# Final RMS norm of the last column range: folding one half's column sum over four partition strips, with constant selector tables and a spread-back matmul

A Trainium2 kernel in raw Bass, reviewed for correctness before it was run.

## The reference

~~~python
import math
import jax, jax.numpy as jnp
from jax import lax
import numpy as np
D_MODEL = 1024
BATCH = 1
SEQ = 2048
DEPTH = 1
DEC_BATCH = 1
DEC_SEQ = 32
PAST_LEN = 512
CHUNK = 64
N_META = 16
D_LRU = 1024
LRU_HEADS = 8
LRU_BLOCK = D_LRU // LRU_HEADS
LRU_C = 8.0
CONV_W = 4
D_POOL = 1024
POOL_WINDOWS = (2, 4, 8, 16)
POOL_GROUPS = len(POOL_WINDOWS)
POOL_GROUP = D_POOL // POOL_GROUPS
POOL_MAX = 16
D_FF = ((8 * D_MODEL // 3 + 255) // 256) * 256
D_IN = D_LRU + D_POOL + 2 * D_MODEL
EPS = 1e-6
kernel_name = 'hawk_pool_hybrid_stream_step'
def _rmsnorm(x, g):
    x32 = x.astype(jnp.float32)
    y = x32 * lax.rsqrt(jnp.mean(x32 * x32, axis=-1, keepdims=True) + EPS)
    return (y * g.astype(jnp.float32)).astype(x.dtype)
def _causal_conv(x, prev, w, b):
    T = x.shape[1]
    xe = jnp.concatenate([prev, x], axis=1)
    y = b + w[0] * xe[:, 0:T]
    for k in range(1, CONV_W):
        y = y + w[k] * xe[:, k:k + T]
    return y, xe[:, -(CONV_W - 1):]
def _lin_combine(left, right):
    a_l, b_l = left
    a_r, b_r = right
    return a_l * a_r, a_r * b_l + b_r
def _rg_lru(x, pos, h0, w_r, b_r, w_i, b_i, lam):
    B, T, C = x.shape
    xh = x.reshape(B, T, LRU_HEADS, LRU_BLOCK)
    r = jax.nn.sigmoid(jnp.einsum('bthi,hij->bthj', xh, w_r).reshape(B, T, C) + b_r)
    i = jax.nn.sigmoid(jnp.einsum('bthi,hij->bthj', xh, w_i).reshape(B, T, C) + b_i)
    log_a = LRU_C * r.astype(jnp.float32) * jax.nn.log_sigmoid(lam.astype(jnp.float32))
    a = jnp.exp(log_a)
    mult = jnp.sqrt(-jnp.expm1(2.0 * log_a))
    mult = jnp.where((pos == 0)[None, :, None], 1.0, mult)
    bt = mult * (i * x).astype(jnp.float32)
    bt = bt.at[:, 0].add(a[:, 0] * h0.astype(jnp.float32))
    _, h = lax.associative_scan(_lin_combine, (a, bt), axis=1)
    return h.astype(x.dtype), h[:, -1].astype(x.dtype)
def _pool_mix(x, pos, prev, w_g, scale):
    B, T, C = x.shape
    P = POOL_MAX - 1
    xe_raw = jnp.concatenate([prev, x], axis=1)
    xe = xe_raw.astype(jnp.float32)
    cs = jnp.cumsum(xe, axis=1)
    cs = jnp.concatenate([jnp.zeros_like(cs[:, :1]), cs], axis=1)
    outs = []
    for g, w in enumerate(POOL_WINDOWS):
        lo, hi = g * POOL_GROUP, (g + 1) * POOL_GROUP
        s = cs[:, P + 1:P + 1 + T, lo:hi] - cs[:, P + 1 - w:P + 1 - w + T, lo:hi]
        cnt = jnp.minimum(w, pos + 1).astype(jnp.float32)[None, :, None]
        outs.append(s / cnt)
    pooled = jnp.concatenate(outs, axis=-1)
    d = (pooled - xe[:, P:]).astype(x.dtype).reshape(B, T, POOL_GROUPS, POOL_GROUP)
    y = jnp.einsum('btgi,gij->btgj', d, w_g).reshape(B, T, C) * scale
    return y, xe_raw[:, -P:]
def _mixer(xn, pos, conv_prev, h0, pool_prev, w_in, conv_w, conv_b, w_r, b_r, w_i, b_i,
           lam, pool_w, pool_scale, w_br_a, w_br_b, w_out):
    proj = xn @ w_in
    x_a, x_b, g_a, g_b = jnp.split(proj, [D_LRU, D_LRU + D_POOL, D_LRU + D_POOL + D_MODEL], axis=-1)
    c_a, conv_state = _causal_conv(x_a, conv_prev, conv_w, conv_b)
    y_a, h_last = _rg_lru(c_a, pos, h0, w_r, b_r, w_i, b_i, lam)
    y_b, pool_state = _pool_mix(x_b, pos, pool_prev, pool_w, pool_scale)
    merged = jax.nn.sigmoid(g_a) * (y_a @ w_br_a) + jax.nn.sigmoid(g_b) * (y_b @ w_br_b)
    return merged @ w_out, conv_state, h_last, pool_state
def _swiglu(xn, w_gu, w_down):
    gu = xn @ w_gu
    g, u = jnp.split(gu, [D_FF], axis=-1)
    return (jax.nn.silu(g) * u) @ w_down
def setup_inputs(seed: int = 0) -> dict:
    key = jax.random.key(seed)
    ks = jax.random.split(key, 26)
    f32 = jnp.float32
    nrm = lambda k, s, sc: jax.random.normal(k, s, f32) * sc
    u = jax.random.uniform(ks[10], (DEPTH, D_LRU), f32, 0.9, 0.999)
    a_base = u ** (1.0 / LRU_C)
    lam = jnp.log(a_base) - jnp.log1p(-a_base)
    return {
        'x_prompt': nrm(ks[0], (BATCH, SEQ, D_MODEL), 1.0),
        'x_sample': nrm(ks[1], (DEC_BATCH, DEC_SEQ, D_MODEL), 1.0),
        'state_conv': nrm(ks[2], (DEPTH, DEC_BATCH, CONV_W - 1, D_LRU), 1.0),
        'state_lru': nrm(ks[3], (DEPTH, DEC_BATCH, D_LRU), 0.5),
        'state_pool': nrm(ks[4], (DEPTH, DEC_BATCH, POOL_MAX - 1, D_POOL), 1.0),
        'meta_tokens': nrm(ks[5], (N_META, D_MODEL), 1.0),
        'norm1_g': 1.0 + nrm(ks[6], (DEPTH, D_MODEL), 0.05),
        'w_in': nrm(ks[7], (DEPTH, D_MODEL, D_IN), D_MODEL ** -0.5),
        'conv_w': nrm(ks[8], (DEPTH, CONV_W, D_LRU), CONV_W ** -0.5),
        'conv_b': nrm(ks[9], (DEPTH, D_LRU), 0.01),
        'lam': lam,
        'w_r': nrm(ks[11], (DEPTH, LRU_HEADS, LRU_BLOCK, LRU_BLOCK), LRU_BLOCK ** -0.5),
        'b_r': nrm(ks[12], (DEPTH, D_LRU), 0.01),
        'w_i': nrm(ks[13], (DEPTH, LRU_HEADS, LRU_BLOCK, LRU_BLOCK), LRU_BLOCK ** -0.5),
        'b_i': nrm(ks[14], (DEPTH, D_LRU), 0.01),
        'pool_w': nrm(ks[15], (DEPTH, POOL_GROUPS, POOL_GROUP, POOL_GROUP), POOL_GROUP ** -0.5),
        'pool_scale': 1.0 + nrm(ks[16], (DEPTH, D_POOL), 0.05),
        'w_br_a': nrm(ks[17], (DEPTH, D_LRU, D_MODEL), D_LRU ** -0.5),
        'w_br_b': nrm(ks[18], (DEPTH, D_POOL, D_MODEL), D_POOL ** -0.5),
        'w_out': nrm(ks[19], (DEPTH, D_MODEL, D_MODEL), D_MODEL ** -0.5),
        'norm2_g': 1.0 + nrm(ks[20], (DEPTH, D_MODEL), 0.05),
        'w_gu': nrm(ks[21], (DEPTH, D_MODEL, 2 * D_FF), D_MODEL ** -0.5),
        'w_down': nrm(ks[22], (DEPTH, D_FF, D_MODEL), D_FF ** -0.5),
        'final_g': 1.0 + nrm(ks[23], (D_MODEL,), 0.05),
    }
def reference(x_prompt, x_sample, state_conv, state_lru, state_pool, meta_tokens,
              norm1_g, w_in, conv_w, conv_b, lam, w_r, b_r, w_i, b_i, pool_w, pool_scale,
              w_br_a, w_br_b, w_out, norm2_g, w_gu, w_down, final_g):
    B = x_prompt.shape[0]
    meta = jnp.broadcast_to(meta_tokens[None].astype(x_prompt.dtype), (B, N_META, D_MODEL))
    xp = jnp.concatenate([meta, x_prompt], axis=1)
    xs = x_sample
    Tp, Ts = xp.shape[1], xs.shape[1]
    pos_p = jnp.arange(Tp, dtype=jnp.int32)
    pos_s = PAST_LEN + jnp.arange(Ts, dtype=jnp.int32)
    zconv = jnp.zeros((B, CONV_W - 1, D_LRU), xp.dtype)
    zh = jnp.zeros((B, D_LRU), xp.dtype)
    zpool = jnp.zeros((B, POOL_MAX - 1, D_POOL), xp.dtype)
    cp_l, hp_l, pp_l, cs_l, hs_l, ps_l = [], [], [], [], [], []
    for l in range(DEPTH):
        lw = (w_in[l], conv_w[l], conv_b[l], w_r[l], b_r[l], w_i[l], b_i[l], lam[l],
              pool_w[l], pool_scale[l], w_br_a[l], w_br_b[l], w_out[l])
        mp, c_p, h_p, p_p = _mixer(_rmsnorm(xp, norm1_g[l]), pos_p, zconv, zh, zpool, *lw)
        ms, c_s, h_s, p_s = _mixer(_rmsnorm(xs, norm1_g[l]), pos_s, state_conv[l], state_lru[l],
                                   state_pool[l], *lw)
        xp = xp + mp
        xs = xs + ms
        xp = xp + _swiglu(_rmsnorm(xp, norm2_g[l]), w_gu[l], w_down[l])
        xs = xs + _swiglu(_rmsnorm(xs, norm2_g[l]), w_gu[l], w_down[l])
        cp_l.append(c_p); hp_l.append(h_p); pp_l.append(p_p)
        cs_l.append(c_s); hs_l.append(h_s); ps_l.append(p_s)
    y_prompt = _rmsnorm(xp, final_g)[:, N_META:]
    y_sample = _rmsnorm(xs, final_g)
    return (y_prompt, y_sample, jnp.stack(cp_l), jnp.stack(hp_l), jnp.stack(pp_l),
            jnp.stack(cs_l), jnp.stack(hs_l), jnp.stack(ps_l))
_drawn_inputs = setup_inputs
def setup_inputs(seed=0):
    import zlib
    import numpy as np
    out = dict(_drawn_inputs(seed))
    spreads = {}
    factors = {'b_r': 24.251, 'b_i': 8.0}
    for name, (base, spread) in spreads.items():
        noise = np.random.default_rng([zlib.crc32(name.encode()), seed]).standard_normal(out[name].shape)
        drawn = base * np.exp(spread * noise) if base else spread * noise
        out[name] = __import__('jax').numpy.asarray(drawn.astype(out[name].dtype))
    for name, factor in factors.items():
        out[name] = (out[name] * factor).astype(out[name].dtype)
    return out
~~~

## The kernel before

This version passed the check below.

Parts that the change does not touch are left out, as marked.

~~~python
import itertools
import numpy as np
import concourse.bass as bass
from concourse import mybir
from contextlib import ExitStack
P = 128
D = 1024
KT = D // P
SEQ, META, DEC = 2048, 16, 32
NB = 5
SB = 2
PT = (432, 416, 384, 416, 416)
BW = (432, 416, 416, 416, 416)
LO = (META, 0, 0, 0, 0)
OFF = (0, 432, 848, 1264, 1680)
COLS = 2096
OUT = 2080
W = 432
LW = 416
CH, PH = 3, 15
WINDOWS = (2, 4, 8, 16)
TW = PH + W
FF = 2816
FT = FF // P
PAIRS = FT // 2
EPS = 1e-6
LRU_C = 8.0
RING = 3
RAW = 3
XR = 4
NT = 3
TH = (348, 346, 346)
TO = (0, 696, 1388)
HW = 348
PROD = (1, 2, 6, 5, 7, 3, 4)
ROLE = {1: 0, 6: 0, 7: 0, 4: 0, 2: 1, 5: 2, 3: 2}
OPENS = (1, 5, 2)
ENDS = (4, 3, 2)
COMBO = {1: 0, 3: 1, 5: 2, 7: 3, 6: 4, 2: 5, 4: 6}
PLAIN = {1: 0, 2: 1, 4: 3}
SUMMED = {6: 0, 3: 1, 7: 2, 5: 3}
GROUPS = ((0, 1), (2, 3), (4, 5), (6, 7), (8, 9, 10))
LASTG = len(GROUPS) - 1
GCOL = (0, 1024, 2048, 3072, 4096)
NCH = 3 * PAIRS
CHUNKS = (0, 8, 8, 9, 8)
EARLY = (("xa", 4), ("xa", 7), ("h", 1), ("h", 2), ("h", 3))
PREPARE = {b: EARLY + ((("a", 1), ("a", 4), ("a", 7)) if b == NB - 1 else (("a", 4), ("b", 1), ("b", 4), ("b", 7))) for b in range(1, NB)}
G1, CW0, CB, BR, BI, LAM, PSC, G2, GF = 0, 1, 5, 6, 7, 8, 9, 10, 11
NCST = 12
S_CP, S_CS, S_HP, S_HS, S_PP, S_PS, NST = 0, 3, 6, 7, 8, 23, 38
LATE = ((), (), (), (0, 1), (3,), (4,), (5,), (6,))
THEN = ((), (), (), (2,), (), (), (), ())
QUAD = ((0, 1, 2), (3, 4, 5))
GA = ((1, 2, 3), (4, 5, 6, 7))
GBP = ((0,), (1, 2), (3,), (4, 5))
# ... lines 57 to 82 left out
    out += [("o", b, m) for m in range(KT)]
    return out
def ffn_steps():
    out = [("gu", 0)]
    for g, pairs in enumerate(GROUPS):
        out += [("gu", p) for p in range(2 * g + 1, min(2 * g + 3, PAIRS))]
        out.append(("dn", g))
    return out
STEPS = ffn_steps()
LAST_STEPS = ((0, 0), (0, 1), (3, 0), (3, 1), (2, 0), (2, 1), (4, 0), (4, 1), (5, 0), (5, 1), (1, 0), (6, 0), (1, 1), (6, 1))
TAIL = (4, 5, 1, 6)
HALF_SUM = ((6, 0), (6, 1))
def dn_steps(s, g):
    if s == NT - 1 and g == LASTG:
        return tuple((k, mp) for k, mp in LAST_STEPS)
    return tuple((k, mp) for k in range(7) for mp in range(2))
def place():
    names, banks, needs, r, cleared = [], [], [], 0, [0] * 4
    for b in range(NB):
        for name in mixer_order(b):
            names.append(name)
            banks.append(r)
            needs.append(banks[:-1].count(r))
            r = (r + 1) % 8
    age = [((r + 1) // 2 + q) % 4 for q in range(4)]
# ... lines 108 to 129 left out
ORDER, BANKS, NEEDS = place()
JOB = {name: n for n, name in enumerate(ORDER)}
BANK = dict(zip(ORDER, BANKS))
NEED = dict(zip(ORDER, NEEDS))
MIXED = [BANKS[:JOB[("gu", 0, 0, 0, 0, 0)]].count(q) for q in range(8)]
# ... lines 135 to 151 left out
SLOTS = slot_order()
SLOT = {name: n for n, name in enumerate(SLOTS)}
NS = len(SLOTS)
STORED = [name for name in SLOTS if len(name) == 3 and name[1] == 1 and name[0] != "b"] + [("w", 0, j) for j in range(KT)]
RAWS = {(s, i): n for n, (s, _, i) in enumerate(STORED)}
NSIDE = 4 * NB + 4
NORM_ORDER = (0, 4, 1, 5, 2, 6, 3, 7)
FINISH = {(1, 2): (0,), (1, 3): (1,), (1, 4): (2,), (1, 5): (3,), (2, 0): (4, 5), (2, 1): (6, 7)}
CORDER = (0, 5, 1, 4, 2, 3, 6)
CFROM = {0: 11, 5: 11, 1: 11, 4: 11, 2: 3, 3: 7, 6: 11}
DIFFS = ("T1", "T3", "T2", "T4")
BESIDE_B = {1: (0,), 3: (5,), 5: (1,)}
BESIDE_O = {2: ("T1", "T3"), 3: ("T2",), 4: (4,), 5: (2,), 6: (3,)}
BESIDE_GU = {1: (0,), 4: (5,)}
BESIDE_DN = {1: (1,), 3: ("T1",), 4: ("T3",), 5: ("T2",), 6: (4,), 7: (2,), 8: (3,)}
# ... lines 167 to 178 left out
LANDED = [16 * (n // 4 + 1) for n in range(NS)]
NARROW = SLOT[("b", NB - 1, 0)]
# ... lines 181 to 192 left out
PLACE, PREV = places(16, RING, True)
RELEASE = list(itertools.accumulate(PREV, max))
RAW_PLACE, RAW_PREV = places(12, RAW, False)
RAW_RELEASE = list(itertools.accumulate(RAW_PREV, max))
# ... lines 197 to 218 left out
def build(nc, dx, dwm, dws, dcst, dfix, dst0, graw, draw, dy, dst, fused, sgu, sdn, x1s, ys):
    f32 = mybir.dt.float32
    f32r = mybir.dt.float32r
    ALU = mybir.AluOpType
    ACT = mybir.ActivationFunctionType
    MUL, ADD, SUB = ALU.mult, ALU.add, ALU.subtract
    base = -(-nc.sbuf_base // 64) * 64
    ctx = ExitStack()
    with ctx:
        def sem(name):
            return ctx.enter_context(nc.semaphore(name))
# ... lines 230 to 252 left out
        state = at(m0 + 53760, "state", [P, KT, NST])
        sums = at(m0 + 54976, "sums", [P, 2, LW], f32r)
        main = at(m0 + 61248, "main", [P, KT, LW])
        sq, tot = at(m0 + 74560, "sq", [P, 2, W]), at(m0 + 78016, "tot", [P, W])
        rstd2 = at(m0 + 80736, "rstd_n2", [P, LW])
        xres = at(m0, "xres", [P, KT, W])
        pbuf = at(m0, "pbuf", [P, 2, 4, 4 * P])
        wextra = at(m0 + 16384, "wextra", [P, 2, KT * P], f32r)
        xacc = at(m0, "xacc", [P, KT, 2 * HW])
        hcomb = at(m0 + 22272, "hcomb", [P, 3, 2, 7, HW], f32r)
        nsq, ntot = at(m0 + 61248, "nsq", [P, 2, 2 * HW]), at(m0 + 66816, "ntot", [P, 2 * HW])
        tailsq, tailsum = at(a0, "tailsq", [P, 8, 2, HW]), at(a0 + 22272, "tailsum", [P, 2, 2, HW])
        nrstd, nsum = at(m0 + 69600, "nrstd", [P, 2 * HW]), at(m0 + 72384, "nsum", [P, 2, 2 * HW], f32r)
        rstd = [rstd0, rstd1, rstd2]
        opnd = [(xhi, xlo), (yhi, ylo)]
        ps = ctx.enter_context(nc.psum_tensor("ps", [P, 8, 512], f32))
        consts_in, tables_in = sem("consts_in"), sem("tables_in")
        x_next, y_kept = [sem(f"x_next{k}") for k in range(XR)], sem("y_kept")
        x_left, x1_kept, x1_in = sem("x_left"), sem("x1_kept"), [sem("x1_in0"), sem("x1_in1")]
        prep_in, prep_out, prep_step = [sem("prep_in0"), sem("prep_in1")], [sem("prep_out0"), sem("prep_out1")], sem("prep_step")
        y_made, y_in, y_diff, a_hi, a_lo = sem("y_made"), [sem("y_in0"), sem("y_in1"), sem("y_in2")], sem("y_diff"), sem("a_hi"), sem("a_lo")
        silu3, h_mult, h_diff = sem("silu3"), sem("h_mult"), sem("h_diff")
        t_sq, t_sum = sem("t_sq"), sem("t_sum")
        n_sq, n_sum, n_hi, n_lo, n_rstd = sem("n_sq"), sem("n_sum"), sem("n_hi"), sem("n_lo"), sem("n_rstd")
        x_in = [sem(f"x_in{k}") for k in range(KT)]
        raw_in, sraw_in = [sem(f"raw_in{q}") for q in range(4)], [sem("sraw_in0"), sem("sraw_in1")]
        w_hi, w_lo, s_hi, s_lo = sem("w_hi"), sem("w_lo"), sem("s_hi"), sem("s_lo")
        y_stored, y_sent, state_stored = [sem("y_stored0"), sem("y_stored1")], sem("y_sent"), sem("state_stored")
        setup = sem("setup")
        lam_exp, lam_chain, lam_done = sem("lam_exp"), sem("lam_chain"), sem("lam_done")
        ready = sem("ready")
        drained = [sem(f"drained{q}") for q in range(8)]
        cleared = [sem(f"cleared{q}") for q in range(4)]
        sum_hi, sum_lo = sem("sum_hi"), sem("sum_lo")
        sq_done, sq_summed, rstd_done = sem("sq_done"), sem("sq_summed"), [sem(f"rstd_done{q}") for q in range(3)]
# ... lines 288 to 296 left out
            "xb_t", "xb_hist", "xb_saved", "wsum", "wfix", "d_done", "d_hi", "d_lo"))
        merged, m_hi, m_lo = sem("merged"), sem("m_hi"), sem("m_lo")
        h_hi, h_lo = sem("h_hi"), sem("h_lo")
        y_done = sem("y_done")
        block = ctx.enter_context(nc.Block())
        def bank(name):
            return ps[:, BANK[name], :]
        def both(name, width):
            first = BANK[name] // 2 * 2
            return ps[:, first:first + 2, 0:width]
        def clear(name):
            return cleared[BANK[name] // 2], NEED[name] + 1
        def chunk(q):
            return main[:].rearrange("p k c -> p (k c)")[:, 512 * (q % 6):512 * (q % 6) + 512]
        def part(j, v):
            if j < 2:
                return tmp[:, 4 * j + v, 0:W]
            n = 4 * (j - 2) + v
            return main[:].rearrange("p k c -> p (k c)")[:, W * n:W * n + W] if n < 7 else sq[:, 0, :]
        def drain(name):
            return drained[BANK[name]], NEED[name] + 1
        def sq_index(kind, b, m):
            at = {"n1": 8 + 16 * (b - 1) if b else 0, "n2": 16 + 16 * b - (8 if b == NB - 1 else 0)}
            return at[kind] + m
        def sum_index(kind, b):
# ... lines 322 to 350 left out
        def gu(s, p, k, v=1):
            return ("gu", s, p, 0, k, v)
        def dn(s, g, mp, k):
            return ("dn", s, g, mp, k, 1)
        def after_gu(s, what, i):
# ... lines 356 to 434 left out
        def _(pool):
# ... lines 436 to 494 left out
            def load_acc(s):
                for n, m in enumerate(NORM_ORDER):
                    if s and n % 4 == 0:
                        pool.wait_ge(y_stored[n // 4], 16 * 4 * s)
                    pool.dma_start(xacc[:, m, 0:2 * TH[s]], x1s[m, :, TO[s]:TO[s] + 2 * TH[s]]).then_inc(x1_in[n // 4], 16)
            def quarter(s, kh, h, first, landed):
                cols = slice(TO[s] + h * TH[s], TO[s] + h * TH[s] + TH[s])
                pool.dma_start(work[:, first:first + 4, 0:TH[s]],
                               ys[4 * kh:4 * kh + 4, :, cols].rearrange("k p c -> p k c")).then_inc(landed, 16)
            def plain_quarters(s):
                if s:
# ... lines 506 to 518 left out
            for b in range(NB):
                chunks = list(prep_range(b))
                if b == 1:
                    pool.wait_ge(ready, JOB[("o", 0, 7)] + 1)
                    prep_load(0)
                    prep_load(1)
# ... lines 525 to 553 left out
            pool.dma_start(dst, state[:]).then_inc(state_stored, 16)
            pool.wait_ge(ready, JOB[("o", NB - 1, 7)] + 1)
            pool.wait_ge(x1_kept, 16 * KT * NB)
            load_acc(0)
            keep_y(NB - 1)
            for s in range(NT - 1):
                pool.wait_ge(y_kept, 16 * KT * NB)
                plain_quarters(s + 1)
                pool.wait_ge(h_lo, 4 * PAIRS * (s + 1))
                mixed_quarters(s + 1)
                last_quarter(s + 1)
                for n, m in enumerate(NORM_ORDER):
                    pool.wait_ge(y_done, 8 * s + n + 1)
                    pool.dma_start(dy[m, :, TO[s]:TO[s] + 2 * TH[s]], xacc[:, m, 0:2 * TH[s]]).then_inc(y_stored[n // 4], 16)
                load_acc(s + 1)
        @block.tensor
        def _(pe):
            def weights(n):
                pe.wait_ge(w_lo, n + 1)
                return ring(n)[:, 0, :], ring(n)[:, 1, :]
            def side(v):
                pe.wait_ge(s_lo, v + 1)
                return sring[:, v % 2, 0, :], sring[:, v % 2, 1, :]
            def free(name):
                if len(name) == 3 and NEED[name]:
                    pe.wait_ge(drained[BANK[name]], NEED[name])
            def hold(name):
                if NEED[name]:
                    pe.wait_ge(cleared[BANK[name] // 2], NEED[name])
                else:
                    for q in range(2):
                        pe.wait_ge(drained[BANK[name] + q], MIXED[BANK[name] + q])
            def product(out, wh, wl, c, xh, xl, first, last, chain=False):
                for q, (wt, x) in enumerate(((wh, xh), (wh, xl), (wl, xh))):
                    mm = nc.tensor.matmul(out, wt[:, c * P:(c + 1) * P], x, start=(first and q == 0), stop=(last and q == 2), skip_group_check=chain)
                return mm
            def full(name, x, before=()):
# ... lines 591 to 596 left out
                for k in range(KT):
                    for sm, v in dict(before).get(k, ()):
                        pe.wait_ge(sm, v)
                    mm = product(out, wh, wl, k, xh[:, k, cols], xl[:, k, cols], k == 0, k == KT - 1)
                mm.then_inc(ready, 1)
            def column_sum(name):
                kind, b, _ = name
                if name == ("n1", 0, 0):
                    pe.wait_ge(sq_summed, sq_index(kind, b, 7) + 1)
                    free(name)
                    nc.tensor.matmul(bank(name)[:, 0:W], ones[:].bitcast(f32), tot[:, 0:W], start=True, stop=True).then_inc(ready, 1)
                    return
                pe.wait_ge(sum_hi, sum_index(kind, b) + 1)
                pe.wait_ge(sum_lo, sum_index(kind, b) + 1)
                if name == ("n2", NB - 1, 0):
                    hold(name)
                else:
                    free(name)
                nc.tensor.matmul(bank(name)[:, 0:LW], ones[:], sums[:, 0, :], start=True, stop=False)
                nc.tensor.matmul(bank(name)[:, 0:LW], ones[:], sums[:, 1, :], start=False, stop=True).then_inc(ready, 1)
            def half_sums(s):
                pe.wait_ge(n_hi, s + 1)
                pe.wait_ge(n_lo, s + 1)
                hold(("n3", s, 0))
                for h in range(2):
                    name, cols = ("n3", s, h), slice(h * TH[s], (h + 1) * TH[s])
                    nc.tensor.matmul(bank(name)[:, 0:TH[s]], ones[:], nsum[:, 0, cols], start=True, stop=False)
                    nc.tensor.matmul(bank(name)[:, 0:TH[s]], ones[:], nsum[:, 1, cols], start=False, stop=True).then_inc(ready, 1)
            def tail_sum(h):
                name, w = ("n3", NT - 1, h), TH[-1]
                hold(name)
                out = bank(name)[:, 0:w]
                if h:
                    pe.wait_ge(t_sum, 4)
                    nc.tensor.matmul(out, ones[:].bitcast(f32), tailsum[:, 1, 0, 0:w], start=True, stop=True).then_inc(ready, 1)
                    return
                pe.wait_ge(t_sum, 6)
                nc.tensor.matmul(out, ones[:].bitcast(f32), tailsum[:, 0, 0, 0:w], start=True, stop=False)
                for q in (6, 7):
                    pe.wait_ge(t_sq, q + 1)
                    for j in range(2):
                        mm = nc.tensor.matmul(out, ones[:].bitcast(f32), tailsq[:, q, j, 0:w], start=False, stop=q == 7 and j == 1)
                mm.then_inc(ready, 1)
            def gate_up(s, p):
                for k, prod in enumerate(PROD):
                    wh, wl = weights(SLOT[("gu", s, p, k)])
                    c = COMBO[prod]
                    if p == 0:
                        pe.wait_ge(a_hi, 7 * s + CORDER.index(c) + 1)
                        pe.wait_ge(a_lo, 7 * s + CORDER.index(c) + 1)
                    hold(("gu", s, p, 0, k, 0))
                    for v in range(2):
                        out = bank(("gu", s, p, 0, k, v))[:, 0:TH[s]]
                        for j in range(4):
                            mm = product(out, wh, wl, 4 * v + j, ycomb[:, c, 0, j, 0:TH[s]], ycomb[:, c, 1, j, 0:TH[s]],
                                         j == 0 and prod in OPENS, j == 3 and prod in ENDS, True)
                        mm.then_inc(ready, 1)
                    if (p, k) == (0, 5):
                        if s:
# ... lines 656 to 658 left out
            def down(s, g):
                n, width = s * PAIRS + GROUPS[g][-1] + 1, len(GROUPS[g])
                def part(k, mp, terms):
                    wh, wl = weights(SLOT[("dn", s, g, k if width == 2 else 2 * k + mp)])
                    c, first = COMBO[PROD[k]], 4 * mp if width == 2 else 0
                    for v in range(2):
# ... lines 665 to 669 left out
                        if terms[-1] == width - 1:
                            mm.then_inc(ready, 1)
                steps = dn_steps(s, g)
                if width == 3:
                    pe.wait_ge(h_hi, 4 * n - 4)
                    pe.wait_ge(h_lo, 4 * n - 4)
                    for k, mp in steps[:4]:
                        hold(("dn", s, g, mp, k, 0))
                        part(k, mp, (0, 1))
                pe.wait_ge(h_hi, 4 * n)
                pe.wait_ge(h_lo, 4 * n)
                for i, (k, mp) in enumerate(steps):
                    if width == 3 and i < 4:
# ... lines 683 to 688 left out
            def gates(b, p):
                wh, wl = side(side_unit(b, p))
                ch, cl = y_of(b)
                for j in range(2):
                    h = 2 * p + j
                    pe.wait_ge(c_hi, b * KT + h + 1)
                    pe.wait_ge(c_lo, b * KT + h + 1)
                    for q, s in enumerate(("gr", "gi")):
                        free((s, b, h))
                        product(bank((s, b, h))[:, 0:BW[b]], wh, wl, 2 * j + q, ch[:, h, 0:BW[b]], cl[:, h, 0:BW[b]],
                                True, True).then_inc(ready, 1)
            def fuse(g):
                ph, pl = side(g)
                (ah, al), (bh, bl) = weights(SLOT[("w", 0, 2 * g)]), weights(SLOT[("w", 0, 2 * g + 1)])
                for q in range(4):
                    name, half = ("w", 0, 4 * g + q), slice(512 * (q % 2), 512 * (q % 2) + 512)
                    free(name)
                    product(bank(name), ph, pl, q // 2, ah[:, half], al[:, half], True, False)
                    product(bank(name), ph, pl, 2 + q // 2, bh[:, half], bl[:, half], False, True).then_inc(ready, 1)
            pe.wait_ge(setup, 1)
            for b in range(NB):
                n8 = b * KT
# ... lines 711 to 742 left out
                for m in range(KT):
                    full(("b", b, m), y_of(b), {0: ((d_hi, upto(b, 6, 1, 2)), (d_lo, upto(b, 6, 1, 2)))} |
                         {k: ((d_hi, upto(b, k + 1, 1, 2)), (d_lo, upto(b, k + 1, 1, 2))) for k in (6, 7)} if m == 0 else ())
                for m in range(KT):
                    full(("o", b, m), merged_of(b), {0: ((m_hi, n8 + 6), (m_lo, n8 + 6)), 6: ((m_hi, n8 + 7), (m_lo, n8 + 7)),
                                                 7: ((m_hi, n8 + 8), (m_lo, n8 + 8))} if m == 0 else ())
            for s in range(NT):
                for what, i in STEPS:
                    if what == "dn":
                        down(s, i)
                        continue
                    gate_up(s, i)
        @block.scalar
        def _(act):
            A = nc.scalar.activation
            def done(name):
                act.wait_ge(ready, JOB[name] + 1)
            def split_hi(n):
                act.wait_ge(raw_in[n % 4], LANDED[n])
                if PREV[n] >= 0:
                    act.wait_ge(ready, slot_end(PREV[n]))
                name, c = SLOTS[n], slot_width(n)
                A(ring(n)[:, 0, 0:c], raw_of(n)[:, 0:c], ACT.Copy,
                  scale=cst[:, PSC, name[2]:name[2] + 1] if name[0] == "w" else 1.0).then_inc(w_hi, 1)
            def split_side(v):
                act.wait_ge(sraw_in[v % 2], 16 * (v // 2 + 1))
                if v >= 2:
                    act.wait_ge(ready, side_end(v - 2))
                A(sring[:, v % 2, 0, :], sraw[:, v % 2, :], ACT.Copy).then_inc(s_hi, 1)
            def ahead(b, s, i):
# ... lines 773 to 783 left out
            def square(kind, b, m, x):
                n = sq_index(kind, b, m)
                if n >= 2:
                    act.wait_ge(sq_summed, n - 1)
                A(sq[:, n % 2, 0:W if (kind, b) == ("n1", 0) else LW], x, ACT.Square).then_inc(sq_done, 1)
            def sum_part(kind, b):
                act.wait_ge(sq_summed, sq_index(kind, b, 7) + 1)
# ... lines 791 to 793 left out
            def root(name, q):
# ... lines 795 to 802 left out
                A(rstd[q][:, 0:width], bank(name)[:, 0:width], ACT.Sqrt, bias=epsc[:, 0:1],
                  scale=1.0 / D).then_inc(cleared[BANK[name] // 2] if last else drained[BANK[name]], 1)
            def normed(b, k):
                act.wait_ge(xr_done, (b - 1) * KT + k + 1)
                A(x_of(b)[0][:, k, 0:LW], tmp[:, 4 + k % 2, 0:LW], ACT.Copy, scale=cst[:, G1, k:k + 1]).then_inc(xn_hi, 1)
                if k < XR:
                    stream(b, k + XR)
                elif b < NB - 1:
                    stream(b + 1, k - XR)
            def conv_in(b, h):
                name, t, pt = ("xa", b, h), tbuf[:, h % 3, :], PT[b]
                if b == 0:
                    act.wait_ge(*drain(name))
                    A(gb[:, h, :], t[:, CH:CH + pt], ACT.Identity, bias=cst[:, CB, h:h + 1],
                      scale=cst[:, CW0 + 3, h:h + 1]).then_inc(c_base, 1)
                    return
                done(name)
# ... lines 820 to 826 left out
                A(gb[:, h, 0:BW[b]], out[:, 0:BW[b]], ACT.Identity, bias=cst[:, CB, h:h + 1],
                  scale=cst[:, CW0 + 3, h:h + 1]).then_inc(drained[BANK[name]], 1)
            def conv_out(b, h):
                act.wait_ge(tap, upto(b, h + 1, 3, 6))
# ... lines 831 to 981 left out
            def norm_root(s):
                w = TH[s]
                done(("n3", s, 1))
                A(halves(nrstd[:, 0:2 * w], s), both(("n3", s, 0), w), ACT.Sqrt, bias=epsc[:, 0:1],
                  scale=1.0 / D).then_inc(cleared[BANK[("n3", s, 0)] // 2], 1)
            def gate_up(s, p):
                n, w, z = s * PAIRS + p, TH[s], p % 3
                for k in range(7):
                    if k == 0:
                        if p == 0:
                            act.wait_ge(a_lo, 7 * s + 6)
                        else:
                            act.wait_ge(h_mult, n)
                            act.wait_ge(h_lo, 4 * n - 3)
                        tap_out(s, p, 0, 0)
                        if s and p == 1:
# ... lines 998 to 1006 left out
                    elif k == 5:
                        if p == PAIRS - 1:
                            ahead_of("gu", s, p, 5)
                        act.wait_ge(*clear(gu(s, p, 5)))
                        A(work[:, 0:3, 0:w], work[:, 0:3, 0:w], ACT.Silu).then_inc(silu3, 1)
                    if p == 0 and k < 4:
# ... lines 1013 to 1027 left out
                done(name)
                act.wait_ge(h_lo, 4 * n)
                A(work[:, 6, 0:w], bank(name)[:, 0:w], ACT.Silu).then_inc(cleared[BANK[name] // 2], 1)
                if s == 0 and p == 1:
                    act.wait_ge(state_stored, 16)
                elif s == 0 and p == 2:
                    act.wait_ge(y_kept, 16 * KT * NB)
                elif p == 2:
                    act.wait_ge(y_done, KT * s)
                rest = splits_after(SLOT[("gu", s, p, 6)])
                if p == PAIRS - 1:
# ... lines 1039 to 1043 left out
                act.wait_ge(h_diff, 3 * n + 2)
                A(hcomb[:, z, 0, 2:5, 0:w], work[:, 3:6, 0:w], ACT.Copy).then_inc(h_hi, 1)
                if p < PAIRS - 1:
                    ahead_of("gu", s, p, 6)
                act.wait_ge(cleared[BANK[name] // 2], NEED[name] + 2)
                A(hcomb[:, z, 0, 5, 0:w], work[:, 10, 0:w], ACT.Copy).then_inc(h_hi, 1)
                act.wait_ge(h_diff, 3 * n + 3)
                A(hcomb[:, z, 0, 6, 0:w], work[:, 6, 0:w], ACT.Copy).then_inc(h_hi, 1)
            def tail_square(k, mp):
                w = TH[-1]
                n = [step for step in LAST_STEPS if step[0] in TAIL].index((k, mp))
                tile, half = part_of(PROD[k], 2 * mp)
                act.wait_ge(*clear(dn(NT - 1, LASTG, mp, k)))
                A(tailsq[:, n, :, 0:w], xacc[:, tile:tile + 2, half * w:half * w + w], ACT.Square).then_inc(t_sq, 1)
            def tail_root(h):
                w, name = TH[-1], ("n3", NT - 1, h)
                done(name)
                A(nrstd[:, h * w:h * w + w], bank(name)[:, 0:w], ACT.Sqrt, bias=epsc[:, 0:1],
                  scale=1.0 / D).then_inc(cleared[BANK[name] // 2], 1)
            def last_down():
                s, g = NT - 1, LASTG
                for at, (k, mp) in enumerate(LAST_STEPS):
                    ahead_of("dn", s, g, 2 * k + mp)
                    if at == 2:
                        A(warm[:], epsc[:], ACT.Sqrt)
                    if (k, mp) == (1, 1):
                        tail_root(1)
                    if at and LAST_STEPS[at - 1][0] in TAIL:
                        tail_square(*LAST_STEPS[at - 1])
                tail_square(*LAST_STEPS[-1])
# ... lines 1074 to 1080 left out
            act.wait_ge(lam_exp, 1)
            A(lac[:, 3, :], lac[:, 2, :], ACT.Exp, scale=-1.0).then_inc(lam_exp, 1)
            for k in range(KT):
                act.wait_ge(x_in[k], 16)
                A(xhi[:, k, :], xres[:, k, :], ACT.Copy, scale=cst[:, G1, k:k + 1]).then_inc(xn_hi, 1)
                if k == 0:
                    split_hi(0)
# ... lines 1088 to 1216 left out
        def _(dve):
            V = nc.vector
# ... lines 1219 to 1526 left out
            def gate_up(s, p):
# ... lines 1528 to 1532 left out
                for k in range(7):
# ... lines 1534 to 1540 left out
                    elif k == 5:
                        add_out(s, p, 5, 1, 2)
                        if early:
                            ahead_of("gu", s, p, 6)
                        dve.wait_ge(*clear(gu(s, p, 5)))
                        dve.wait_ge(silu3, n + 1)
                        V.tensor_tensor(work[:, 7:10, 0:w], work[:, 7:10, 0:w], work[:, 0:3, 0:w], MUL).then_inc(h_mult, 1)
# ... lines 1548 to 1553 left out
                if not early:
                    dve.wait_ge(h_hi, 4 * n + 1)
                    V.tensor_tensor(hl[:, 0:2, :], work[:, 7:10:2, 0:w], hh[:, 0:2, :].bitcast(f32), SUB).then_inc(h_lo, 1)
                name = gu(s, p, 6)
                done(name)
                dve.wait_ge(*clear(name))
                V.tensor_tensor(work[:, 10, 0:w], bank(name)[:, 0:w], work[:, 6, 0:w], MUL).then_inc(cleared[BANK[name] // 2], 1)
                dve.wait_ge(cleared[BANK[name] // 2], NEED[name] + 2)
                dve.wait_ge(h_diff, 3 * n + 2)
                V.tensor_tensor(work[:, 6, 0:w], work[:, 10, 0:w], work[:, 5, 0:w], SUB).then_inc(h_diff, 1)
                if early:
                    split_lo(rest[0])
                    dve.wait_ge(h_hi, 4 * n + 1)
                    V.tensor_tensor(hl[:, 0:2, :], work[:, 7:10:2, 0:w], hh[:, 0:2, :].bitcast(f32), SUB).then_inc(h_lo, 1)
                    split_lo(rest[1])
                dve.wait_ge(h_hi, 4 * n + 2)
                V.tensor_tensor(hl[:, 2:5, :], work[:, 3:6, 0:w], hh[:, 2:5, :].bitcast(f32), SUB).then_inc(h_lo, 1)
                if not early:
                    for q in rest:
# ... lines 1573 to 1575 left out
            def hidden_rest(s, p):
                n, w, z = s * PAIRS + p, TH[s], p % 3
                hl, hh = hcomb[:, z, 1, :, 0:w], hcomb[:, z, 0, :, 0:w]
                dve.wait_ge(h_hi, 4 * n + 3)
                V.tensor_tensor(hl[:, 5, :], work[:, 10, 0:w], hh[:, 5, :].bitcast(f32), SUB).then_inc(h_lo, 1)
                dve.wait_ge(h_hi, 4 * n + 4)
                V.tensor_tensor(hl[:, 6, :], work[:, 6, 0:w], hh[:, 6, :].bitcast(f32), SUB).then_inc(h_lo, 1)
            def add_down(s, g, k, mp):
                name, w = dn(s, g, mp, k), TH[s]
                tile, half = part_of(PROD[k], 2 * mp)
                out = xacc[:, tile:tile + 2, half * w:half * w + w]
                done(name)
                if k in (1, 4, 5):
                    dve.wait_ge(*clear(dn(s, g, mp, {1: 0, 4: 3, 5: 2}[k])))
                elif g:
                    dve.wait_ge(*clear(dn(s, g - 1, mp, {0: 1, 2: 5, 3: 4, 6: 6}[k])))
                elif k == 0:
                    dve.wait_ge(x1_in[mp], 16 * 4 * (s + 1))
                V.tensor_tensor(out, both(name, w), out, ADD).then_inc(cleared[BANK[name] // 2], 1)
            def split_lo(n):
                dve.wait_ge(w_hi, n + 1)
                name, c = SLOTS[n], slot_width(n)
                if name[0] == "w":
                    V.scalar_tensor_tensor(ring(n)[:, 1, :], raw_of(n), cst[:, PSC, name[2]:name[2] + 1],
                                           ring(n)[:, 0, :].bitcast(f32), MUL, SUB).then_inc(w_lo, 1)
                else:
                    V.tensor_tensor(ring(n)[:, 1, 0:c], raw_of(n)[:, 0:c], ring(n)[:, 0, 0:c].bitcast(f32), SUB).then_inc(w_lo, 1)
            def split_side(v):
                dve.wait_ge(s_hi, v + 1)
                V.tensor_tensor(sring[:, v % 2, 1, :], sraw[:, v % 2, :], sring[:, v % 2, 0, :].bitcast(f32), SUB).then_inc(s_lo, 1)
            def ahead(b, s, i):
                ahead_of(s, b, i)
            def ahead_of(*name):
                for n in splits_after(SLOT[name] - 1) if SLOT[name] else [RING]:
                    split_lo(n)
            def tail_add(h, q, first=None):
                w = TH[-1]
                out = tailsum[:, h, :, 0:w]
                dve.wait_ge(t_sq, q + 1)
                if first is None:
                    V.tensor_tensor(out, out, tailsq[:, q, :, 0:w], ADD).then_inc(t_sum, 1)
                else:
                    V.tensor_tensor(out, tailsq[:, first, :, 0:w], tailsq[:, q, :, 0:w], ADD).then_inc(t_sum, 1)
            def tail_fold(h):
                w = TH[-1]
                V.tensor_tensor(tailsum[:, h, 0, 0:w], tailsum[:, h, 0, 0:w], tailsum[:, h, 1, 0:w], ADD).then_inc(t_sum, 1)
            def tail_invert(h):
                w = TH[-1]
                dve.wait_ge(*clear(("n3", NT - 1, h)))
                V.reciprocal(nrstd[:, h * w:h * w + w], nrstd[:, h * w:h * w + w]).then_inc(n_rstd, 1)
            def tail_finish(h, m):
                cols = slice(h * TH[-1], h * TH[-1] + TH[-1])
                dve.wait_ge(n_rstd, 2 * (NT - 1) + 2 - h)
                V.scalar_tensor_tensor(xacc[:, m, cols], xacc[:, m, cols], cst[:, GF, m:m + 1], nrstd[:, cols], MUL, MUL).then_inc(y_done, 1)
            def last_down():
                s, g = NT - 1, LASTG
                for at, (k, mp) in enumerate(LAST_STEPS):
                    if at:
                        ahead_of("dn", s, g, 2 * k + mp)
                    add_down(s, g, k, mp)
                    if (k, mp) == (1, 0):
                        dve.wait_ge(t_sum, 2)
                        tail_add(1, 3)
                        dve.wait_ge(t_sum, 3)
                        tail_fold(1)
                    if (k, mp) == (5, 0):
                        tail_add(1, 1, 0)
                    elif (k, mp) == (5, 1):
                        dve.wait_ge(t_sum, 1)
                        tail_add(1, 2)
                    elif (k, mp) == (6, 0):
                        tail_invert(1)
                    elif (k, mp) == (1, 1):
                        tail_add(0, 5, 4)
                        dve.wait_ge(t_sum, 5)
                        tail_fold(0)
                        tail_finish(1, 0)
                for m in range(1, KT):
                    tail_finish(1, m)
                tail_invert(0)
                for m in range(KT):
                    tail_finish(0, m)
            V.memset(epsc[:], EPS)
            V.memset(ones[:].bitcast(f32), 1.0).then_inc(setup, 1)
            dve.wait_ge(consts_in, 16)
            chain = [0]
            def link(ins):
                chain[0] += 1
                ins.then_inc(lam_chain, 1)
                dve.wait_ge(lam_chain, chain[0])
            lam = cst[:, LAM, :]
            link(V.tensor_scalar(lac[:, 2, :], lam, -1.0, None, MUL))
            V.tensor_tensor(lac[:, 2, :], lac[:, 2, :], lam, ALU.max).then_inc(lam_exp, 1)
            for k in range(KT):
                dve.wait_ge(xn_hi, k + 1)
                V.scalar_tensor_tensor(xlo[:, k, :], xres[:, k, :], cst[:, G1, k:k + 1], xhi[:, k, :].bitcast(f32), MUL, SUB).then_inc(xn_lo, 1)
                if k == 0:
                    split_lo(0)
# ... lines 1674 to 1683 left out
            for b in range(NB):
# ... lines 1685 to 1721 left out
                for m in range(KT):
# ... lines 1723 to 1727 left out
                    else:
                        dve.wait_ge(sig_a, m + 1)
                    V.tensor_tensor(ga[:, m, :], bank(name)[:, 0:LW], ga[:, m, :], MUL).then_inc(drained[BANK[name]], 1)
                    if b and m == 0:
                        invert(("n2", b - 1, 0), 2)
# ... lines 1733 to 1805 left out
def kernel(x_prompt, x_sample, state_conv, state_lru, state_pool, meta_tokens, norm1_g, w_in, conv_w, conv_b,
# ... lines 1807 to 1809 left out
    A = np.asarray
# ... lines 1811 to 1843 left out
    ins = [nc.dram_tensor(k, v.shape, f32, kind="ExternalInput").ap() for k, v in arrays.items()]
    dy = nc.dram_tensor("dy", (KT, P, NB * LW), f32, kind="ExternalOutput").ap()
    dst = nc.dram_tensor("dst", (P, KT, NST), f32, kind="ExternalOutput").ap()
    fused = nc.dram_tensor("fused", (KT, P, D), f32, kind="Internal").ap()
    sgu = nc.dram_tensor("sgu", graw.shape, f32, kind="Internal").ap()
    sdn = nc.dram_tensor("sdn", draw.shape, f32, kind="Internal").ap()
    x1s = nc.dram_tensor("x1s", (KT, P, NB * LW), f32, kind="Internal").ap()
    ys_ = nc.dram_tensor("ys", (KT, P, NB * LW), f32, kind="Internal").ap()
# ... lines 1852 to 1864 left out
~~~

## The change

The last half-range's norm sits on the critical tail of the kernel, so the change shortens the square root and reciprocal on it. The 346 column sums of half 0 are folded into four strips of at most 87 columns, one per group of 32 partitions, using a sliding selector `pick`. `Sqrt` and `reciprocal` then run over 87 columns instead of 346, and four matmuls against `lift` spread the result back over all partitions into a PSUM bank that the final scaling reads directly. The last down step is also split into two single-tile adds and squares, so that squaring and summing start earlier, and Pool builds the two tables while the last down group runs.

~~~diff
--- before.py
+++ after.py
@@ -91,8 +91,10 @@
 STEPS = ffn_steps()
 LAST_STEPS = ((0, 0), (0, 1), (3, 0), (3, 1), (2, 0), (2, 1), (4, 0), (4, 1), (5, 0), (5, 1), (1, 0), (6, 0), (1, 1), (6, 1))
 TAIL = (4, 5, 1, 6)
 HALF_SUM = ((6, 0), (6, 1))
+FOLD = -(-TH[-1] // 4)
+STRIPS = tuple(slice(FOLD * g, min(FOLD * g + FOLD, TH[-1])) for g in range(4))
 def dn_steps(s, g):
     if s == NT - 1 and g == LASTG:
         return tuple((k, mp) for k, mp in LAST_STEPS)
     return tuple((k, mp) for k in range(7) for mp in range(2))
@@ -261,8 +263,9 @@
         xacc = at(m0, "xacc", [P, KT, 2 * HW])
         hcomb = at(m0 + 22272, "hcomb", [P, 3, 2, 7, HW], f32r)
         nsq, ntot = at(m0 + 61248, "nsq", [P, 2, 2 * HW]), at(m0 + 66816, "ntot", [P, 2 * HW])
         tailsq, tailsum = at(a0, "tailsq", [P, 8, 2, HW]), at(a0 + 22272, "tailsum", [P, 2, 2, HW])
+        pick, lift = at(m0 + 61248, "pick", [P, 7, 32]), at(m0 + 62144, "lift", [P, 4, P])
         nrstd, nsum = at(m0 + 69600, "nrstd", [P, 2 * HW]), at(m0 + 72384, "nsum", [P, 2, 2 * HW], f32r)
         rstd = [rstd0, rstd1, rstd2]
         opnd = [(xhi, xlo), (yhi, ylo)]
         ps = ctx.enter_context(nc.psum_tensor("ps", [P, 8, 512], f32))
@@ -271,9 +274,9 @@
         x_left, x1_kept, x1_in = sem("x_left"), sem("x1_kept"), [sem("x1_in0"), sem("x1_in1")]
         prep_in, prep_out, prep_step = [sem("prep_in0"), sem("prep_in1")], [sem("prep_out0"), sem("prep_out1")], sem("prep_step")
         y_made, y_in, y_diff, a_hi, a_lo = sem("y_made"), [sem("y_in0"), sem("y_in1"), sem("y_in2")], sem("y_diff"), sem("a_hi"), sem("a_lo")
         silu3, h_mult, h_diff = sem("silu3"), sem("h_mult"), sem("h_diff")
-        t_sq, t_sum = sem("t_sq"), sem("t_sum")
+        t_sq, t_sum, t_spread, t_zero, t_pick = sem("t_sq"), sem("t_sum"), sem("t_spread"), sem("t_zero"), sem("t_pick")
         n_sq, n_sum, n_hi, n_lo, n_rstd = sem("n_sq"), sem("n_sum"), sem("n_hi"), sem("n_lo"), sem("n_rstd")
         x_in = [sem(f"x_in{k}") for k in range(KT)]
         raw_in, sraw_in = [sem(f"raw_in{q}") for q in range(4)], [sem("sraw_in0"), sem("sraw_in1")]
         w_hi, w_lo, s_hi, s_lo = sem("w_hi"), sem("w_lo"), sem("s_hi"), sem("s_lo")
@@ -305,8 +308,10 @@
             first = BANK[name] // 2 * 2
             return ps[:, first:first + 2, 0:width]
         def clear(name):
             return cleared[BANK[name] // 2], NEED[name] + 1
+        def spread():
+            return ps[:, BANK[("n3", NT - 1, 0)] + 1, 0:TH[-1]]
         def chunk(q):
             return main[:].rearrange("p k c -> p (k c)")[:, 512 * (q % 6):512 * (q % 6) + 512]
         def part(j, v):
             if j < 2:
@@ -565,8 +570,15 @@
                 for n, m in enumerate(NORM_ORDER):
                     pool.wait_ge(y_done, 8 * s + n + 1)
                     pool.dma_start(dy[m, :, TO[s]:TO[s] + 2 * TH[s]], xacc[:, m, 0:2 * TH[s]]).then_inc(y_stored[n // 4], 16)
                 load_acc(s + 1)
+            pool.wait_ge(h_lo, 4 * PAIRS * NT)
+            nc.gpsimd.memset(pick[:], 0.0).then_inc(t_zero, 1)
+            nc.gpsimd.memset(lift[:], 0.0).then_inc(t_zero, 1)
+            pool.wait_ge(t_zero, 2)
+            nc.gpsimd.memset(pick[:, 3, :], 1.0).then_inc(t_pick, 1)
+            for g in range(4):
+                nc.gpsimd.memset(lift[32 * g:32 * g + 1, g, :], 1.0).then_inc(t_pick, 1)
         @block.tensor
         def _(pe):
             def weights(n):
                 pe.wait_ge(w_lo, n + 1)
@@ -629,15 +641,28 @@
                 if h:
                     pe.wait_ge(t_sum, 4)
                     nc.tensor.matmul(out, ones[:].bitcast(f32), tailsum[:, 1, 0, 0:w], start=True, stop=True).then_inc(ready, 1)
                     return
+                def strips(x, first, last):
+                    for g, cols in enumerate(STRIPS):
+                        mm = nc.tensor.matmul(bank(name)[:, 0:cols.stop - cols.start], pick[:, 3 - g:7 - g, :], x[:, cols],
+                                              start=first and g == 0, stop=last and g == 3, skip_group_check=True)
+                    return mm
+                pe.wait_ge(t_pick, 5)
                 pe.wait_ge(t_sum, 6)
-                nc.tensor.matmul(out, ones[:].bitcast(f32), tailsum[:, 0, 0, 0:w], start=True, stop=False)
-                for q in (6, 7):
-                    pe.wait_ge(t_sq, q + 1)
-                    for j in range(2):
-                        mm = nc.tensor.matmul(out, ones[:].bitcast(f32), tailsq[:, q, j, 0:w], start=False, stop=q == 7 and j == 1)
-                mm.then_inc(ready, 1)
+                strips(tailsum[:, 0, 0, :], True, False)
+                pe.wait_ge(t_sq, 7)
+                for j in range(2):
+                    strips(tailsq[:, 6, j, :], False, False)
+                pe.wait_ge(t_sq, 8)
+                strips(tailsq[:, 7, 0, :], False, False)
+                pe.wait_ge(t_sq, 9)
+                strips(tailsq[:, 7, 1, :], False, True).then_inc(ready, 1)
+            def tail_spread():
+                pe.wait_ge(n_rstd, 2 * NT)
+                for g, cols in enumerate(STRIPS):
+                    mm = nc.tensor.matmul(spread()[:, cols], lift[:, g, :], nrstd[:, 0:cols.stop - cols.start], start=True, stop=True)
+                mm.then_inc(t_spread, 1)
             def gate_up(s, p):
                 for k, prod in enumerate(PROD):
                     wh, wl = weights(SLOT[("gu", s, p, k)])
                     c = COMBO[prod]
@@ -751,8 +776,9 @@
                     if what == "dn":
                         down(s, i)
                         continue
                     gate_up(s, i)
+            tail_spread()
         @block.scalar
         def _(act):
             A = nc.scalar.activation
             def done(name):
@@ -1052,13 +1078,23 @@
             def tail_square(k, mp):
                 w = TH[-1]
                 n = [step for step in LAST_STEPS if step[0] in TAIL].index((k, mp))
                 tile, half = part_of(PROD[k], 2 * mp)
-                act.wait_ge(*clear(dn(NT - 1, LASTG, mp, k)))
+                step = clear(dn(NT - 1, LASTG, mp, k))
+                if (k, mp) == LAST_STEPS[-1]:
+                    for j in range(2):
+                        act.wait_ge(step[0], step[1] + j)
+                        A(tailsq[:, n, j, 0:w], xacc[:, tile + j, half * w:half * w + w], ACT.Square).then_inc(t_sq, 1)
+                    return
+                act.wait_ge(*step)
                 A(tailsq[:, n, :, 0:w], xacc[:, tile:tile + 2, half * w:half * w + w], ACT.Square).then_inc(t_sq, 1)
             def tail_root(h):
                 w, name = TH[-1], ("n3", NT - 1, h)
                 done(name)
+                if h == 0:
+                    A(nrstd[:, 0:FOLD], bank(name)[:, 0:FOLD], ACT.Sqrt, bias=epsc[:, 0:1],
+                      scale=1.0 / D).then_inc(cleared[BANK[name] // 2], 1)
+                    return
                 A(nrstd[:, h * w:h * w + w], bank(name)[:, 0:w], ACT.Sqrt, bias=epsc[:, 0:1],
                   scale=1.0 / D).then_inc(cleared[BANK[name] // 2], 1)
             def last_down():
                 s, g = NT - 1, LASTG
@@ -1590,8 +1626,12 @@
                 elif g:
                     dve.wait_ge(*clear(dn(s, g - 1, mp, {0: 1, 2: 5, 3: 4, 6: 6}[k])))
                 elif k == 0:
                     dve.wait_ge(x1_in[mp], 16 * 4 * (s + 1))
+                if s == NT - 1 and g == LASTG and (k, mp) == LAST_STEPS[-1]:
+                    for j in range(2):
+                        V.tensor_tensor(out[:, j, :], both(name, w)[:, j, :], out[:, j, :], ADD).then_inc(cleared[BANK[name] // 2], 1)
+                    return
                 V.tensor_tensor(out, both(name, w), out, ADD).then_inc(cleared[BANK[name] // 2], 1)
             def split_lo(n):
                 dve.wait_ge(w_hi, n + 1)
                 name, c = SLOTS[n], slot_width(n)
@@ -1621,13 +1661,19 @@
                 V.tensor_tensor(tailsum[:, h, 0, 0:w], tailsum[:, h, 0, 0:w], tailsum[:, h, 1, 0:w], ADD).then_inc(t_sum, 1)
             def tail_invert(h):
                 w = TH[-1]
                 dve.wait_ge(*clear(("n3", NT - 1, h)))
-                V.reciprocal(nrstd[:, h * w:h * w + w], nrstd[:, h * w:h * w + w]).then_inc(n_rstd, 1)
+                cols = slice(w, 2 * w) if h else slice(0, FOLD)
+                V.reciprocal(nrstd[:, cols], nrstd[:, cols]).then_inc(n_rstd, 1)
             def tail_finish(h, m):
                 cols = slice(h * TH[-1], h * TH[-1] + TH[-1])
-                dve.wait_ge(n_rstd, 2 * (NT - 1) + 2 - h)
-                V.scalar_tensor_tensor(xacc[:, m, cols], xacc[:, m, cols], cst[:, GF, m:m + 1], nrstd[:, cols], MUL, MUL).then_inc(y_done, 1)
+                if h:
+                    dve.wait_ge(n_rstd, 2 * NT - 1)
+                    factor = nrstd[:, cols]
+                else:
+                    dve.wait_ge(t_spread, 1)
+                    factor = spread()
+                V.scalar_tensor_tensor(xacc[:, m, cols], xacc[:, m, cols], cst[:, GF, m:m + 1], factor, MUL, MUL).then_inc(y_done, 1)
             def last_down():
                 s, g = NT - 1, LASTG
                 for at, (k, mp) in enumerate(LAST_STEPS):
                     if at:
@@ -1649,11 +1695,13 @@
                         tail_add(0, 5, 4)
                         dve.wait_ge(t_sum, 5)
                         tail_fold(0)
                         tail_finish(1, 0)
-                for m in range(1, KT):
+                for m in range(1, 6):
                     tail_finish(1, m)
                 tail_invert(0)
+                for m in range(6, KT):
+                    tail_finish(1, m)
                 for m in range(KT):
                     tail_finish(0, m)
             V.memset(epsc[:], EPS)
             V.memset(ones[:].bitcast(f32), 1.0).then_inc(setup, 1)
~~~

## The check

The check is the build for the chip, then a run in the instruction-level simulator with its race detector on. The run must end, and the outputs must be finite and agree with the reference within bounds. The ways it can end:

A. it passes
B. a data race: two accesses to the same memory (SBUF, PSUM or DRAM) that nothing orders, a PSUM bank conflict among them
C. a semaphore race: a wait that different increments can meet, or an increment or clear that is not ordered with a wait and can change what the wait sees
D. deadlock or hang: instructions wait on each other for ever, whether the build finds the cycle, the simulator stops, or the run times out
E. NaN or inf turns up in an output or on the way
F. wrong values: finite, but they differ from the reference by more than the check allows
G. a read of memory that was never written or still holds another tile's data, or an access out of bounds
H. the build refuses the kernel: no space, an operand or instruction that the hardware rules do not allow, or a check of the builder such as low-precision accumulation
I. the chip stops the program with an error

## The review, before the run

**Placement of the new tables (least trusted).** `pick` is put at `m0 + 61248` (7·32·4 = 896 bytes) and `lift` at `m0 + 62144` (2048 bytes, to `m0 + 64192`). They share the start of `nsq`, but `hcomb` is there too. `hcomb` is `[P, 3, 2, 7, HW]` from `m0 + 22272`. One `z` plane takes 2·7·348·4 = 19488 bytes, so `z = 2` begins at 22272 + 38976 = 61248, the address of `pick`.

Inside that plane each hi slot takes 1392 bytes:
- `pick` covers bytes 0–896, in hi slot 0.
- `lift` covers bytes 896–2944: the rest of slot 0, all of slot 1, and the first 160 bytes of slot 2.

**Who still reads that plane.** `z = p % 3`, and the last group is `(8, 9, 10)`, so pair 8 lives in `z = 2`. Its readers are the PE matmuls of `down(2, 4)`. By `COMBO[PROD[k]]`, slot 0 is read at k=0, slot 2 at k=3 and slot 1 at k=5. `LAST_STEPS` puts `(5, 0)` and `(5, 1)` at positions 8 and 9 of 14.

**What orders Pool after them.** Only `pool.wait_ge(h_lo, 4 * PAIRS * NT)`, that is 132. `h_lo` is raised by DVE when the hidden values have been produced, not when they have been consumed. PE itself waits for the same 132 (`pe.wait_ge(h_lo, 4 * n)`, n = 33) before running steps 4–13 on all three pairs. Pool and PE are therefore released together.

Pool zeroes `lift` while PE still has several steps to go before `(5, 0)`, which would then read zeros and ones as pair 8's hi part. The k=0 and k=3 reads of pairs 8 and 9 are issued before PE's wait, but Pool has no edge from PE for those either. `t_pick` orders only the later reads of the tables, in `tail_sum` and `tail_spread`. No Pool wait on `ready` closes this.

The older `nrstd` overlay was safe. Half 1 covers lo slot 0, and its write follows `done(("n3", NT - 1, 1))`, after the k=0 steps. Half 0 covers hi slot 6 and is written after `(6, 1)`.

The operand line of `down` is elided, but the writes to `hcomb`, the `z` rule and `COMBO` fix what it must read.

**Earlier users of these bytes.** The `nsq` work for s = 0 and 1 ends before `y_done` 16, which Pool waited for. Safe.

**Fold arithmetic.** `pick[:, 3 - g:7 - g, :]` places the ones block at output partitions 32g–32g+31. Strips are 87, 87, 87 and 85 wide. The first `start=True` matmul covers all 87 columns, so the two unused columns of the last group are zero; epsilon keeps them finite. `lift` row 32g broadcasts the right strip. The numerics are sound.

**PSUM.** Only one accumulating group is open in the `n3` bank. The four `start=True` spread matmuls write disjoint columns and none accumulates. The PSUM page of the Trainium skill says a start clears written-bits and not data, so this is safe. `spread()` uses `BANK + 1`, the partner bank if the placement is even; that placement code is elided. DVE takes only one PSUM input there.

**Counts.**
- `t_sq` reaches 9, because the last square is split in two. PE waits for 7, 8 and 9 before the matching reads.
- The last `add_down` raises `cleared` twice and ACT waits for `step[1] + j`. A later job on that pair would see one extra count, but only `n3` half 0 follows, presumably on another pair.
- `n_rstd`: half 1 gives 5 and half 0 gives 6, matching `2 * NT - 1` and `2 * NT`.
- `t_zero` 2 and `t_pick` 5 match five later memsets.
- `t_spread` is raised by the last of the in-order matmuls, and DVE waits for 1.

**Build.** A three-dimensional stationary operand `[P, 4, 32]` is contiguous and has 128 columns; a small risk of refusal remains.

The unordered Pool write against PE's reads of pair 8 should be reported before wrong outputs are compared.

A 3%, B 84%, C 1%, D 1%, E 1%, F 4%, G 1%, H 4%, I 1%
Forecast: B

## The result

The version failed with a data race.

~~~text
RaceCondition: Single-core race (core 0)
WRITE(pick_91) without proper synchronization with prior op READ(hcomb_86) which is PE instruction #15168, but this WRITE is only synchronized with PE instructions through #15147.
Prior Instruction I-19344 :  PE Matmult out=[dt.float32@ps_set+1536:[[4096, 128], [1, 346]]] in=[dt.float32r@hcomb_86_set+9744:[[14616, 128], [1, 346]], dt.float32r@wlast_50_set+1152:[[6144, 128], [1, 128]]] start_tensor_calc=False stop_tensor_calc=False tile_size=(128, 128) tile_position=(0, 0) 
Current Instruction I-2245 :  PL Memset wait:S[h_lo]>=132 out=[dt.float32@pick_91_set:[[224, 128], [1, 224]]] mode=Const constant=0  update:S[t_zero]++1
~~~

## The repair

A later version passed the same check. Against the failing version:

~~~diff
--- before.py
+++ after.py
@@ -258,19 +258,19 @@
         sq, tot = at(m0 + 74560, "sq", [P, 2, W]), at(m0 + 78016, "tot", [P, W])
         rstd2 = at(m0 + 80736, "rstd_n2", [P, LW])
         xres = at(m0, "xres", [P, KT, W])
         pbuf = at(m0, "pbuf", [P, 2, 4, 4 * P])
         wextra = at(m0 + 16384, "wextra", [P, 2, KT * P], f32r)
         xacc = at(m0, "xacc", [P, KT, 2 * HW])
         hcomb = at(m0 + 22272, "hcomb", [P, 3, 2, 7, HW], f32r)
         nsq, ntot = at(m0 + 61248, "nsq", [P, 2, 2 * HW]), at(m0 + 66816, "ntot", [P, 2 * HW])
         tailsq, tailsum = at(a0, "tailsq", [P, 8, 2, HW]), at(a0 + 22272, "tailsum", [P, 2, 2, HW])
-        pick, lift = at(m0 + 61248, "pick", [P, 7, 32]), at(m0 + 62144, "lift", [P, 4, P])
+        pick, lift = at(m0 + 64032, "pick", [P, 7, 32]), at(m0 + 64928, "lift", [P, 4, P])
         nrstd, nsum = at(m0 + 69600, "nrstd", [P, 2 * HW]), at(m0 + 72384, "nsum", [P, 2, 2 * HW], f32r)
         rstd = [rstd0, rstd1, rstd2]
         opnd = [(xhi, xlo), (yhi, ylo)]
         ps = ctx.enter_context(nc.psum_tensor("ps", [P, 8, 512], f32))
         consts_in, tables_in = sem("consts_in"), sem("tables_in")
         x_next, y_kept = [sem(f"x_next{k}") for k in range(XR)], sem("y_kept")
         x_left, x1_kept, x1_in = sem("x_left"), sem("x1_kept"), [sem("x1_in0"), sem("x1_in1")]
         prep_in, prep_out, prep_step = [sem("prep_in0"), sem("prep_in1")], [sem("prep_out0"), sem("prep_out1")], sem("prep_step")
         y_made, y_in, y_diff, a_hi, a_lo = sem("y_made"), [sem("y_in0"), sem("y_in1"), sem("y_in2")], sem("y_diff"), sem("a_hi"), sem("a_lo")
@@ -565,24 +565,26 @@
                 pool.wait_ge(y_kept, 16 * KT * NB)
                 plain_quarters(s + 1)
                 pool.wait_ge(h_lo, 4 * PAIRS * (s + 1))
                 mixed_quarters(s + 1)
                 last_quarter(s + 1)
                 for n, m in enumerate(NORM_ORDER):
                     pool.wait_ge(y_done, 8 * s + n + 1)
                     pool.dma_start(dy[m, :, TO[s]:TO[s] + 2 * TH[s]], xacc[:, m, 0:2 * TH[s]]).then_inc(y_stored[n // 4], 16)
                 load_acc(s + 1)
-            pool.wait_ge(h_lo, 4 * PAIRS * NT)
+            pool.wait_ge(ready, JOB[dn(NT - 1, LASTG, 1, 4)] + 1)
             nc.gpsimd.memset(pick[:], 0.0).then_inc(t_zero, 1)
+            pool.wait_ge(t_zero, 1)
             nc.gpsimd.memset(lift[:], 0.0).then_inc(t_zero, 1)
             pool.wait_ge(t_zero, 2)
             nc.gpsimd.memset(pick[:, 3, :], 1.0).then_inc(t_pick, 1)
             for g in range(4):
+                pool.wait_ge(t_pick, g + 1)
                 nc.gpsimd.memset(lift[32 * g:32 * g + 1, g, :], 1.0).then_inc(t_pick, 1)
         @block.tensor
         def _(pe):
             def weights(n):
                 pe.wait_ge(w_lo, n + 1)
                 return ring(n)[:, 0, :], ring(n)[:, 1, :]
             def side(v):
                 pe.wait_ge(s_lo, v + 1)
                 return sring[:, v % 2, 0, :], sring[:, v % 2, 1, :]
~~~

## Which parts matter

Each of these was run through the same check:

- only the part of the repair at lines 267 to 267 (from `pick, lift = at(m0 + 61248, "pick", [P, 7, 32]), at(m0 + 62144, "lift"`) of the failing version: failed with a data race, as before
- only the part of the repair at lines 574 to 576 (from `pool.wait_ge(h_lo, 4 * PAIRS * NT)`) of the failing version: read memory that it had not written, or went out of bounds ("RuntimeError: Attempt to read data for sbuf tensor hcomb_86 (id: 43) accessed memory that's potentially conflicting with /   - lift_92 (line 233, ")
- only the part of the repair at lines 580 to 580 (from `nc.gpsimd.memset(lift[32 * g:32 * g + 1, g, :], 1.0).then_inc(t_pick, `) of the failing version: failed with a data race, as before
- the repair without its part at lines 267 to 267 (from `pick, lift = at(m0 + 61248, "pick", [P, 7, 32]), at(m0 + 62144, "lift"`) of the failing version: read memory that it had not written, or went out of bounds ("RuntimeError: Attempt to read data for sbuf tensor hcomb_86 (id: 43) accessed memory that's potentially conflicting with /   - lift_92 (line 233, ")
- the repair without its part at lines 574 to 576 (from `pool.wait_ge(h_lo, 4 * PAIRS * NT)`) of the failing version: failed with a data race, as before
- the repair without its part at lines 580 to 580 (from `nc.gpsimd.memset(lift[32 * g:32 * g + 1, g, :], 1.0).then_inc(t_pick, `) of the failing version: failed with a data race ("RaceCondition: Serialization hazard (Pool instruction with Q7 core 2 writing SBUF partitions 32-47 then Pool instruction with Q7 core 0 writing SBUF partitions 32-47): the earlier instruction is Pool instruction #373 and engine Pool is only synchronized with Pool instructions through #372 when the current instruction issues; two Q7 cores both reading, or both writing, the same 16 SBUF partitions at the same time can corrupt data and hang the Pool engine (seen on trn2 hardware). Make the Pool engine wait for the earlier instruction's completion before it ")

## Why

**The fault.** Two lines make it together. The first is `pick, lift = at(m0 + 61248, "pick", [P, 7, 32]), at(m0 + 62144, "lift", [P, 4, P])`. The second is `pool.wait_ge(h_lo, 4 * PAIRS * NT)` in front of the memsets.

`hcomb` starts at `m0 + 22272`, and one `z` plane is 2·7·348 = 4872 elements, or 19488 bytes. Plane `z = 2` therefore starts at element 9744, byte `m0 + 61248`, which is the address of `pick`. Pair 8 lives there in the last range, because 8 % 3 = 2. The tool's `hcomb_86_set+9744` is that place: plane 2, hi, slot 0.

`h_lo` reaches 4·11·3 = 132 when DVE has made the last hidden part. DVE got that far by waiting for the last gate/up job, so the wait proves only that PE has finished its gate/up matmuls. The reads of pair 8 in `down(2, 4)` come after those.

The instruction numbers fit. The first four steps run pairs 8 and 9 only, three matmuls per term. Count from #15148, with two terms and two `v` per part. The 21st matmul is then the third product of pair 8 in `(0, 1)`, `v = 1`: the last read of hi slot 0. This assumes that only matmuls are numbered and that the elided loop in `part` runs that way.

**The repair.**

- *The wait.* `pool.wait_ge(ready, JOB[dn(NT - 1, LASTG, 1, 4)] + 1)` is raised by PE at the end of step `(4, 1)`, the eighth of fourteen. By then PE has done k = 0, 3, 2 and 4, which read slots 0, 2, 4 and 3. Without this part the race is as before.
- *The move.* `pick` now starts at `m0 + 64032`, which is 2·1392 bytes into the plane. The two tables end at `m0 + 66976`, so they cover slots 2 and 3 and the first 160 bytes of slot 4, all consumed. At the old address `lift` covered slot 1, which k = 5 reads only in the ninth and tenth steps. With the wait alone, or with everything but the move, the simulator refuses a read of `hcomb_86` that conflicts with `lift_92`. The move alone keeps the race.
- *The loop wait.* `pool.wait_ge(t_pick, g + 1)` removes a second, separate fault. Without it the tool reports a hazard between Pool instructions: core 2 writing partitions 32-47, then core 0 writing them. The earlier one must be the 128-partition `pick[:, 3, :]` memset, since `t_zero` 2 covers the zeroing ones. The later one is `lift[32 * g:32 * g + 1, g, :]` with g = 1. The addresses do not overlap; the partitions do.

All three parts are needed. The first two together end the clash with PE's reads of pair 8: Pool now waits for the reader, and writes only where reading is over.

**Not settled.** `pool.wait_ge(t_zero, 1)` was never run apart from the `ready` wait. Both memsets around it cover all 128 partitions, so whether it is needed is open. Keeping the old address and waiting for step `(5, 1)` instead, with the Pool waits added, would also clear slots 0 to 2; not run.

## On a chip

Yes. Pool is released at the same count as PE, so its zeros and ones can land in pair 8's hi part before the k = 5 matmuls read it, which gives wrong sums in the last range; this rests on the code and on the Trainium skill's "Trainium Architecture — The Big Picture", which calls unsynchronised access to the same memory by independent engines a real hazard. The second fault, between Pool memsets, can corrupt data and hang the Pool engine, and the tool message says this was seen on trn2 hardware.

## The review in hindsight

The review was right about the letter and the cause. The deciding step was turning the shape of `hcomb` into bytes, "so `z = 2` begins at 22272 + 38976 = 61248, the address of `pick`", and then asking what `h_lo` proves: "when the hidden values have been produced, not when they have been consumed". It put the k = 5 reads first, while the tool named a read of slot 0; the review covered that too, in "Pool has no edge from PE for those either". The k = 5 reads turned out to matter for the repair, since the wait without the move still failed on `lift`.

It missed the second fault. It closed the Pool memsets with a count, "`t_zero` 2 and `t_pick` 5 match five later memsets", and did not ask what orders one memset after another. The code shows a 128-partition memset followed by one-partition memsets at partitions 32, 64 and 96 with no wait between. "GPSIMD Engine Reference" of the Trainium skill says consecutive Pool instructions are no barrier between cores, which was reason to look. That page gives partition 32 to core 2, however, so that core 0 does the later write is known only from the tool message.

## What to carry to other kernels

When a new buffer is laid over an old one, compute the byte range down to the inner slots and find the last reader of each slot. The write must be ordered after that reader's completion, for example by a wait on a count that the reader raises or one that follows its completion; a count that says the old data was produced does not by itself prove that it was consumed. If the wait comes before the whole old buffer is dead, the overlay must lie only in slots whose reads are over. On Pool, put a wait between a memset over all partitions and one that starts at a higher partition, even when their addresses are disjoint.
